# A change to a kernel

A Trainium2 kernel in raw Bass for eight cores. Each change is traced through the code before it is run; then its result is given, and at the end why.

## The inputs

From the reference program:

~~~python
D_MODEL = 2048
BATCH = 4
SEQ = 2048
DEPTH = 1
DA_HEADS = 8
DA_HEAD_DIM = 64
D_ATTN = DA_HEADS * 2 * DA_HEAD_DIM
ROPE_THETA = 500000.0
ROT_DIM = DA_HEAD_DIM // 4
Q_BLOCK = 128
D_CONV = 1024
CONV_WIDTH = 31
NORM_EPS = 1e-6
SUBLN_EPS = 1e-5
LN_EPS = 1e-5
SPLITS = (D_ATTN, D_ATTN, D_ATTN, D_ATTN, 2 * D_CONV, D_CONV, D_MODEL, D_MODEL)
D_IN = D_ATTN * 4 + 2 * D_CONV + D_CONV + 2 * D_MODEL
kernel_name = 'hybrid_diffattn_conformer_gated_merge'
def setup_inputs(seed: int = 0) -> dict:
    key = jax.random.key(seed)
    ks = jax.random.split(key, 20)
    f32 = jnp.float32
    L = DEPTH
    def nrm(k, shape, scale):
        return jax.random.normal(k, shape, f32) * scale
    return {
        'x': jax.random.normal(ks[0], (BATCH, SEQ, D_MODEL), f32),
        'norm_pre_w': 1.0 + nrm(ks[1], (L, D_MODEL), 0.01),
        'w_in': nrm(ks[2], (L, D_MODEL, D_IN), D_MODEL ** -0.5),
        'lambda_q1': nrm(ks[3], (L, DA_HEAD_DIM), 0.1),
        'lambda_k1': nrm(ks[4], (L, DA_HEAD_DIM), 0.1),
        'lambda_q2': nrm(ks[5], (L, DA_HEAD_DIM), 0.1),
        'lambda_k2': nrm(ks[6], (L, DA_HEAD_DIM), 0.1),
        'subln_w': 1.0 + nrm(ks[7], (L, 2 * DA_HEAD_DIM), 0.01),
        'w_o_attn': nrm(ks[8], (L, D_ATTN, D_MODEL), D_ATTN ** -0.5),
        'b_glu': nrm(ks[9], (L, 2 * D_CONV), 0.01),
        'w_dw': nrm(ks[10], (L, CONV_WIDTH, D_CONV), CONV_WIDTH ** -0.5),
        'b_dw': nrm(ks[11], (L, D_CONV), 0.01),
        'ln_g': 1.0 + nrm(ks[12], (L, D_CONV), 0.01),
        'ln_b': nrm(ks[13], (L, D_CONV), 0.01),
        'w_pw2': nrm(ks[14], (L, D_CONV, D_MODEL), D_CONV ** -0.5),
        'b_pw2': nrm(ks[15], (L, D_MODEL), 0.01),
        'w_out': nrm(ks[16], (L, D_MODEL, D_MODEL), D_MODEL ** -0.5),
        'norm_post_w': 1.0 + nrm(ks[17], (L, D_MODEL), 0.01),
    }
~~~

## The kernel

This version passes the check below. Parts that the changes do not touch are left out, as marked.

~~~python
import collections
import math
from contextlib import ExitStack
import numpy as np
import ml_dtypes
import concourse.bass as bass
import concourse.mybir as mybir
from concourse.bass_utils import run_bass_kernel_spmd
F32 = mybir.dt.float32
BF16 = mybir.dt.bfloat16
I32 = mybir.dt.int32
AF = mybir.ActivationFunctionType
ALU = mybir.AluOpType
AX = mybir.AxisListType
D = 2048
S = 2048
NB = 4
DIN = 11264
C_Q, C_K, C_V, C_ZA, C_GLU, C_ZC, C_GA, C_GC = 0, 1024, 2048, 3072, 4096, 6144, 7168, 9216
LAM_INIT = 0.8 - 0.6 * math.exp(-0.3 * 0)
ROPE_THETA = 500000.0
CF_BGLU, CF_BDW, CF_LNG, CF_LNB, CF_BPW2, CF_WPRE, CF_SUBLN, CF_N = 0, 16, 24, 32, 40, 56, 72, 200
CW_N = 512
CB_ID, CB_TRI, CB_P32, CB_N = 0, 128, 256, 288
FAMILY = {"glu_v": ("gluT", "gluA", "gluU"), "root_v": ("rs", "dg", "dgx"), "sumsq_v": ("s1", "s2"),
# ... lines 26 to 31 left out
COUNTED_ON = {piece: name for name, pieces in FAMILY.items() for piece in pieces}
class Book:
    def __init__(self, nc, es, sems, known=None):
        self.nc, self.es, self.sems, self.known = nc, es, sems, known
        self.now, self.at = {}, {}
    def sem(self, name):
        if name not in self.sems:
            self.sems[name] = self.es.enter_context(self.nc.semaphore(name))
        return self.sems[name]
    def step(self, name, key, by):
        assert (name,) + key not in self.at, (name, key)
        on = COUNTED_ON.get(name, name)
        self.now[on] = self.now.get(on, 0) + by
        self.at[(name,) + key] = self.now[on]
        return self.sem(on), by
    def done(self, name, *key):
        return self.step(name, key, 1)
    def landed(self, name, *key):
        return self.step(name, key, 16)
    def made(self, name, *key):
        return COUNTED_ON.get(name, name), self.known[(name,) + key] if self.known is not None else 0
class Lane:
    def __init__(self, eng, book):
        self.eng, self.book, self.passed = eng, book, {}
    def wait_ge(self, name, value):
        if value > self.passed.get(name, 0):
            self.passed[name] = value
            self.eng.wait_ge(self.book.sem(name), value)
def panel_cols():
    def rng(c, n=256):
        return list(range(c, c + n))
    def dims(c, j):
        return [c + 64 * hc + 8 * jj + d for jj in (2 * j, 2 * j + 1) for hc in range(16) for d in range(8)]
    p = [rng(C_GLU + 128 * c, 128) + rng(C_GLU + 1024 + 128 * c, 128) for c in range(8)]
    p += [rng(C_ZA + 256 * g) for g in range(4)]
    p += [dims(C_Q, j) for j in range(4)] + [dims(C_K, j) for j in range(4)]
    p += [rng(C_V), rng(C_V + 256), rng(C_ZC), rng(C_V + 512), rng(C_ZC + 256), rng(C_V + 768), rng(C_ZC + 512), rng(C_ZC + 768)]
    for k in range(8):
        p += [rng(C_GA + 256 * k), rng(C_GC + 256 * k)]
    return p
P_GLU, P_ZA, P_Q0, P_Q, P_K0, P_K, P_F = 0, 8, 12, 13, 16, 17, 28
P_V = (20, 21, 23, 25)
P_ZC = (22, 24, 26, 27)
LAST = {0: 2, 1: 2, 2: 3}
ND = 144
X0_N, X0_W = 6, 768
class Half:
    def __init__(self, half):
        self.half = half
        if half == 0:
# ... lines 82 to 97 left out
        self.nk = (self.no + self.nx) // 128
# ... lines 99 to 103 left out
        self.kg = [(self.halo + c, n, self.first + c, True) for c, n in self.fg]
        if self.nx:
            self.kg += [(c, 384, c, False) for c in (0, 384, 768)]
    def came(self, i):
        if i in self.x0:
            return [('x0%d' % d, 0) for d in self.x0[i]]
        return [('xs%d' % (i % 8), i)]
    def steps(self):
        out = []
        for si, (q0, nq) in enumerate(self.slots):
# ... lines 114 to 126 left out
class Bump:
    def __init__(self, base, at=0):
        self.base, self.at = base if isinstance(base, tuple) else (base,), at
    def bf(self, n):
        at, base, size = self.at // 2, self.base[0], self.base[0].shape[1]
        if at + n > size and len(self.base) > 1:
            at, base = max(at - size, 0), self.base[1]
            self.at = 2 * (size + at)
        self.at += 2 * n
        assert at + n <= base.shape[1]
        return base[:, at:at + n]
    def f32(self, n):
        return self.bf(2 * n).bitcast(F32)
    def skip(self, n):
        self.at += n
        return self
def memory(nc, H, ps, mem, cfs, cbs, r1a):
    NO, NH, NU, NX, HALO, NT, NK = H.no, H.nh, H.nu, H.nx, H.halo, H.nt, H.nk
    XM, FM = max(n for _, n in H.xg), max(n for _, n in H.fg)
    NG = len(H.fg)
    KG = H.kg
    half = H.half
    NA = 6
    def sb(name, cols, dt):
        return mem.enter_context(nc.sbuf_tensor("%s%d" % (name, half), [128, cols], dt))[:, :]
# ... lines 152 to 212 left out
    m.at = max(m.at, mq.at)
# ... lines 214 to 230 left out
    KT = [m.bf(128 * NK) for k in range(2)]
    QT = [m.bf(NO) for k in range(2)]
    VA = [m.bf(NK * 260).rearrange("p (m h e) -> p m h e", m=NK, h=2) for k in range(2)]
    ET = [m.bf(1024).rearrange("p (c n) -> p c n", c=2) for k in range(4)]
# ... lines 235 to 255 left out
    xs.append(mi.f32(4 * XM))
    def piece(i):
        n = H.xg[i // 4][1]
        v = x0[:, 4 * n * i:4 * n * (i + 1)] if i < 4 else xs[i % 8][:, 0:4 * n]
        return v.rearrange("p (a n) -> p a n", a=4)
# ... lines 261 to 271 left out
class Plan:
    def __init__(self, H):
        self.units = []
        self.loaded, self.panel_end = set(), {}
        self.empties = {}
        self.v_event = {}
        self.pairs = [(h,) + st for h in range(8) for st in H.steps()]
        self.takes = self.ropes = self.outs = self.scales = self.vs = 0
        self.subs = {}
        self.order(H)
    def add(self, *unit):
        self.units.append(unit)
    def panel(self, k):
        for n in range(LAST.get(k, k + 3) + 1):
            if n < P_F and n not in self.loaded:
                self.loaded.add(n)
                self.add('w', n, None, self.panel_end.get(n - 4))
    def take(self, ids, event):
        b = ids[self.takes % len(ids)]
        self.takes += 1
        freed = self.empties.get(b)
        self.empties[b] = event
        return b, freed
    def order(self, H):
        add = self.add
        NX, NT, NK, NG, KG = H.nx, H.nt, H.nk, len(H.fg), H.kg
        def own_run(i):
            add('cast', i)
            add('sq', i)
            if i % 4:
                add('sum', i - 1)
            if i % 4 == 3:
                add('sum', i)
        gnum = {}
        def glu(cc, g):
            self.panel(P_GLU + cc)
            gnum[cc, g] = len(gnum)
            add('glu', cc, g, gnum[cc, g])
            if g == 2:
                self.panel_end[cc] = ('gluP', gnum[cc, g], 0)
        def glu_ev(cc, g):
            add('glu_ev', cc, g, gnum[cc, g])
# ... lines 314 to 370 left out
        nx, NP = [0], 4 * len(H.xtg)
        def oth_run():
            if nx[0] > 0:
                add('xsum', nx[0] - 1)
                if nx[0] + 3 < NP:
                    add('xtl', nx[0] + 3, None)
            if nx[0] < NP:
                add('xcast', nx[0])
            nx[0] += 1
        glu_ev(2, 2)
        nc_ = [0]
        def next_conv():
            c = nc_[0]
            nc_[0] += 1
            add('conv', c)
            if c + 1 < 8:
                add('shift', c + 1)
                add('wd', c + 1)
        for n, (cc, g) in enumerate((cc, g) for cc in range(3, 8) for g in range(3)):
# ... lines 390 to 414 left out
        self.takes = 0
        all8 = list(range(8))
        epi = [0]
        def next_epi():
            if epi[0] < 8:
                add('ln', epi[0])
                epi[0] += 1
        def cs_scale(g):
            add('crs', g, self.scales)
            self.scales += 1
        def rope(pk, isq, g):
            self.panel(pk)
            r, o = self.ropes, self.outs
            self.ropes += 1
            self.outs += 2
            t = self.takes
            got = [self.take(all8, ('rp', r, ci)) for ci in range(2)]
            add('rope', pk, isq, g, r, o, t, got)
            self.panel_end[pk] = ('kqP', t + 1)
        def plain(pk, isq, jp, ci, g):
            self.panel(pk)
            o, t = self.outs, self.takes
            self.outs += 1
            b, freed = self.take(all8, ('ko', o))
            add('plain', pk, isq, 2 * jp + ci, ci, g, o, t, b, freed)
            self.panel_end[pk] = ('kqP', t)
# ... lines 441 to 477 left out
        self.finish(H)
    def v_group(self, H, g, ids):
        out = []
        for tiles in units(0, H.nk):
            box = {}
            def piece(c, tiles=tiles, box=box):
                if c == 0:
                    box['v'] = self.vs
                    self.vs += 1
                    event = ('vA' if H.half == 0 or self.vs % 2 else 'vD', box['v'])
                    box['b'] = self.take(ids, event)
                    for kt in tiles:
                        self.v_event[g, kt] = event
                    self.panel(P_V[g])
                self.add('v', g, box['v'], tiles, c, box['b'][0], box['b'][1])
                if c == 2 * len(tiles) - 1:
                    self.panel_end[P_V[g]] = ('vP', box['v'])
            out += [lambda c=c, piece=piece: piece(c) for c in range(2 * len(tiles))]
        return out
    def attention(self, H):
        add, pairs = self.add, self.pairs
        NS, NG, NT, NA = len(H.slots), len(H.fg), H.nt, 6
        now = {'pe': 0.0, 'dve': 0.0}
        masks, urgent, lazy, zlate, scaled = [], [], [], [], set()
        fb = [6, 7]
        self.takes = 0
        def spent(e, us):
            now[e] = (max(now['dve'], now['pe']) if e == 'dve' else now['pe']) + us
        def run_first(q):
            _, _, cost, unit = q.pop(0)
            spent('dve', cost)
            add(*unit)
            if unit[0] == 'osc' and unit[2] == NT - 1:
                scaled.add(unit[1])
        def pump():
            while now['dve'] <= now['pe'] + 1.0:
                for q in (urgent, lazy):
                    if q and q[0][1] <= now['pe']:
                        run_first(q)
                        break
                else:
                    return
        def run_zlate(flush=False):
            while zlate:
                unit = zlate.pop(0)
                add(*unit)
                if unit[0] == 'prod':
                    spent('dve', 0.6)
                if not flush:
                    return
        def run_masks(upto):
            while masks and masks[0][0] <= upto:
                add('mask', *masks.pop(0))
                spent('dve', 0.3)
        def qk(n):
            ent = pairs[n][4]
            pb = 2 * (n % 2)
            add('qk', n, (self.empties.get(pb), self.empties.get(pb + 1)))
            self.empties[pb] = self.empties[pb + 1] = ('exp', n)
            spent('pe', sum(x[2] for x in ent) / 1280.0)
            for k, (kt, qo, qn, o, masked) in enumerate(ent):
                if masked:
                    masks.append((n, k, o))
        def pv(n):
            h, si, q0, nq, ent, first, final = pairs[n]
            add('pv', n, [self.empties.get(4 + x) for x in range(nq)] if first else ())
            spent('pe', 0.16 * sum(x[2] // 128 for x in ent))
            if final:
                finalize(n, h, si, q0, nq)
        def finalize(n, h, si, q0, nq):
            fk = NS * h + si
            while urgent and urgent[0][0] <= fk - NA:
                run_first(urgent)
            while lazy and lazy[0][0] <= h - 4:
                run_first(lazy)
            add('fin', fk, n, nq)
            self.subs[fk] = nq
            for x in range(nq):
                self.empties[4 + x] = ('fin', fk)
            if H.half:
                spent('dve', 0.7)
            ready = now['pe'] + (0.0 if H.half else 2.0)
            urgent.append((fk, ready, 0.28, ('row', fk, nq)))
            urgent.append((fk, ready, 0.34, ('rowl', fk, nq)))
            urgent.append((fk, ready, 0.53, ('o0', fk, nq)))
            for sub in range(nq):
                urgent.append((fk, ready, 0.46, ('o1', fk, sub, h, q0 + sub)))
                urgent.append((fk, ready, 0.46, ('oq', fk, sub, h, q0 + sub)))
            if si == NS - 1 and h % 2:
                for j in range(13):
                    lazy.append((h - 1, ready, 0.27, ('oroot', h - 1, j, fk, nq - 1)))
                for x in (h - 1, h):
                    for i in range(NT):
                        lazy.append((h - 1, ready, 0.28, ('osc', x, i)))
        def block(n, pieces):
            run_masks(n + 1)
            for k in (n + 2, n + 3):
                if k < len(pairs):
                    qk(k)
            first = len(pieces) // 2
            if not pairs[n][6] and len(pieces) % 2:
                first += 1
            for k, share in ((n, pieces[:first]), (n + 1, pieces[first:])):
                run_zlate()
                pump()
                for piece in share:
                    piece()
                    spent('pe', 0.8)
                    pump()
                if k == n + 1:
                    run_masks(n + 2)
                pv(k)
                if pairs[k][6] and pairs[k][1] == NS - 1 and pairs[k][0] + 2 < 8:
                    add('load_head', pairs[k][0] + 2)
        def turns(h, ids):
            def turn(i0, i1):
                assert h in scaled
                b, freed = self.take(ids, ('tuA' if h % 2 else 'tuD', h, i0))
                add('turn', h, i0, i1, b, freed)
            return [lambda i0=i0: turn(i0, min(i0 + 5, NT)) for i0 in range(0, NT, 5)]
        def zc(cc, g):
            box = {}
            def piece(c):
                if c == 0:
                    box['b'] = self.take(fb, ('zt', cc, g))
                    self.panel(P_ZC[cc // 2])
                add('zc', cc, g, c, box['b'][0], box['b'][1])
                if c == 3:
                    self.panel_end[P_ZC[cc // 2]] = ('zcP', cc, g)
                    run_zlate(True)
                    add('zev', cc, g, box['b'][0])
                    spent('dve', 0.6)
                    zlate.extend((('tanh', cc, g), ('prod', cc, g)))
            return [lambda c=c: piece(c) for c in range(4)]
        assert len(pairs) % 8 == 0
        per = len(pairs) // 4
        qk(0)
        qk(1)
        for q in range(4):
            fill = []
            if q == 3:
                self.merge_panel(0)
                self.merge_panel(1)
                for k in range(2 if H.nx else 1):
                    add('wop', k, ('vP', self.vs - 1))
            shuf = [f for h in range(6) for f in turns(h, fb)]
            for what in H.fill[q]:
                if what[0] == 'v':
                    fill += self.v_group(H, what[1], fb)
                else:
                    zcu = [(cc, k) for cc in what[1:] for k in range(NG)]
                    for n, (cc, k) in enumerate(zcu):
                        fill += zc(cc, k)
                        if (cc, k) == (5, NG - 1):
                            fill.append(lambda: self.merge_panel(2))
                        if q == 3 and n >= 2:
                            for _ in range(-(-len(shuf) // (len(zcu) - n))):
                                fill.append(shuf.pop(0))
            if q == 3:
                assert not shuf
                fill.append(lambda: self.merge_panel(3))
            done, many = 0, per // 2
            spread = many - (1 if H.fill[q][-1][0] == 'v' else 0)
            for k in range(many):
                upto = min(len(fill), int(round(len(fill) * (k + 1.0) / spread)))
                block(per * q + 2 * k, fill[done:upto])
                done = upto
            assert done == len(fill)
        run_zlate(True)
        while urgent:
            run_first(urgent)
        while lazy:
            run_first(lazy)
        self.takes = 0
        self.rest = [f for h in (6, 7) for f in turns(h, [2, 6])]
    def merge_panel(self, n):
        self.add('w', P_F + n, None, self.panel_end[P_F + n - 4])
    def merge(self, H):
        add, NG = self.add, len(H.fg)
        it = 0
        for pi in range(8):
            for ci in range(2):
                for tg in range(NG):
                    if it == 0:
                        add('mhead', 0, 0, 0, 0, [self.empties[b] for b in (0, 1, 3)])
                        add('mhead', 1, 0, 0, 1, [self.empties[b] for b in (4, 5, 7)])
                        for f in self.rest:
                            f()
                        if not H.nx:
                            add('wop', 1, ('tuP', 7, 5))
                    elif it > 1:
                        add('mhead', it, pi, ci, tg, ())
                    add('mtail', it, pi, ci, tg, [self.empties[2 + 4 * it]] if it < 2 else ())
                    it += 1
            for n in (2 * pi, 2 * pi + 1):
                self.panel_end[P_F + n] = ('mH', it - 1, n % 2)
                if n + 4 < 16:
                    self.merge_panel(n + 4)
            if pi + 2 < 8:
                add('wop', pi + 2, ('mO', it - 1))
            if 2 <= pi < 6:
                add('woutA', pi - 2)
            if pi == 6:
                add('woutB', 0, ('mH', it - 1, 0))
                add('woutB', 1, ('mH', it - 1, 1))
        add('woutB', 2, ('mH', it - 1, 0))
        add('woutB', 3, ('mH', it - 1, 1))
    def finish(self, H):
        add, NT = self.add, H.nt
# ... lines 687 to 704 left out
        add('gend')
def units(n0, n1):
    return [list(range(k, min(k + 2, n1))) for k in range(n0, n1, 2)]
def bank_of(ps):
    def bank(b, n=512, off=0):
        return ps[:, 512 * b + off:512 * b + off + n]
    return bank
def panel_view(M, k):
    slot = k % 4
    return M.wring[:, 4096 * slot:4096 * (slot + 1)].rearrange("p (a n) -> p a n", a=16)
def token_tile(H, M, kt):
    if kt < H.nx // 128:
        return M.hTx[:, :, 128 * kt:128 * kt + 128]
    c = H.halo + 128 * kt - H.nx
    return M.hTo[:, :, c:c + 128]
def group_view(H, M, g):
    c, n, t0, own = H.kg[g]
    if own:
        return M.hTo[:, :, c:c + n], M.R1[:, c:c + n]
    return M.hTx[:, :, c:c + n], M.Rx[:, c:c + n]
def tiles_of(H, g):
    c, n = H.xg[g]
    return [c, c + 128, c + n - 128]
def tensor(eng, H, M, book, plan, ps):
    w, done, made = Lane(eng, book), book.done, book.made
    bank = bank_of(ps)
    NX, NT, NG = H.nx, H.nt, len(H.fg)
    pairs = plan.pairs
    def weights(k, dc):
        w.wait_ge(*made('W%d%d' % (k % 4, dc // 4), k))
    def own_tokens():
        w.wait_ge(*made('castv', 10))
        w.wait_ge(*made('casta', 11))
    def foreign_tokens():
        w.wait_ge(*made('xcastv', 4 * len(H.xtg) - 2))
        w.wait_ge(*made('xcasta', 4 * len(H.xtg) - 1))
        w.wait_ge(*made('halo', 0))
    def projection(pk, ci, g, b, freed, *event):
        wv, (tok, _) = panel_view(M, pk), group_view(H, M, g)
        n = H.kg[g][1]
        (own_tokens if H.kg[g][3] else foreign_tokens)()
        if freed:
            w.wait_ge(*made(*freed))
        for dc in range(16):
            weights(pk, dc)
            mm = eng.matmul(bank(b, n), lhsT=wv[:, dc, 128 * ci:128 * ci + 128], rhs=tok[:, dc, :], start=(dc == 0), stop=(dc == 15))
        mm.then_inc(*done(*event))
    for what, *a in plan.units:
        if what == 'cols':
            g, = a
            w.wait_ge(*made('init', 1))
            w.wait_ge(*made('sum', 4 * g + 3, 2))
            if g:
                w.wait_ge(*made('rs', g - 1, 0))
            for i, c in enumerate(tiles_of(H, g)):
                mm = eng.matmul(bank(6, 1, i), lhsT=M.So[:, c:c + 128], rhs=M.onesf[:, 0:1], start=True, stop=True)
            mm.then_inc(*done('cols', g))
        elif what == 'fac':
            g, = a
# ... lines 764 to 784 left out
        elif what == 'own_cols':
            w.wait_ge(*made('sum', 11, 2))
            w.wait_ge(*made('rs', 2, 0))
            for i in range(NT):
                c = H.halo + 128 * i
                mm = eng.matmul(bank(6, 1, i), lhsT=M.So[:, c:c + 128], rhs=M.onesf[:, 0:1], start=True, stop=True)
            mm.then_inc(*done('cols', 'own'))
        elif what == 'conv':
            cc, = a
# ... lines 794 to 820 left out
        elif what == 'stats':
            for e in a[0]:
                w.wait_ge(*made(*e))
            for k, sv, nm in ((0, M.s1, 's1'), (1, M.s2, 's2')):
                for th, (c, n) in enumerate(H.fg):
                    w.wait_ge(*made(nm, 7 * NG + th))
                    eng.matmul(bank(2 + NG * k + th, n), lhsT=M.onesf, rhs=sv[:, c:c + n], start=True, stop=True).then_inc(*done('stat', k, th))
        elif what == 'rope':
            pk, isq, g, r, o, t, got = a
# ... lines 830 to 834 left out
        elif what == 'oth_cols':
# ... lines 836 to 838 left out
            for i in range(9):
                mm = eng.matmul(bank(6, 1, i), lhsT=M.Sx[:, 128 * i:128 * i + 128], rhs=M.onesf[:, 0:1], start=True, stop=True)
            mm.then_inc(*done('cols', 'oth'))
        elif what == 'oth_spread':
            for g in range(3):
                w.wait_ge(*made('dgx', 3 * g + 2))
                w.wait_ge(*made(*a[0][g]))
                for i in range(3):
                    mm = eng.matmul(bank(7 - g, 128, 128 * i), lhsT=M.onesf, rhs=M.dgx[3 * g + i], start=True, stop=True)
                mm.then_inc(*done('spread', g))
        elif what == 'v':
            g, v, tiles, c, b, freed = a
# ... lines 851 to 877 left out
        elif what == 'pv':
# ... lines 879 to 885 left out
            for k, x in enumerate(ent):
                if x[4]:
                    w.wait_ge(*made('mask', n, k))
                w.wait_ge(*made(*plan.v_event[h // 2, x[0]]))
            todo = [(kt, (qo + 128 * x) // 128, o + 128 * x) for kt, qo, qn, o, masked in ent for x in range(qn // 128)]
            for i, (kt, sub, o) in enumerate(todo):
# ... lines 892 to 909 left out
        elif what == 'turn':
            h, i0, i1, b, freed = a
            w.wait_ge(*made('osc', h, i1 - 1))
            w.wait_ge(*made(*freed))
            for i in range(i0, i1):
                mm = eng.transpose(out=bank(b).bitcast(BF16)[:, 128 * (i - i0):128 * (i - i0) + 128], in_=M.zoz[:, i, 128 * h:128 * h + 128],
                                   identity=M.ident)
            mm.then_inc(*done('tuP', h, i0))
        elif what == 'mhead':
            it, pi, ci, tg, freed = a
# ... lines 920 to 933 left out
            w.wait_ge(*made('wop%d' % (pi % 2), pi))
            w.wait_ge(*made('prod', 7, NG - 1))
            if it >= 2:
                w.wait_ge(*made('mF2', it - 2))
# ... lines 938 to 953 left out
        elif what == 'gmm':
            i, k = a
            IT = 16 * NG
# ... lines 957 to 973 left out
def scalar(eng, H, M, book, plan, ps, io):
    w, done, made = Lane(eng, book), book.done, book.made
    bank = bank_of(ps)
    NX, NT, NG, half = H.nx, H.nt, len(H.fg), H.half
    pairs = plan.pairs
    for what, *a in plan.units:
# ... lines 980 to 991 left out
        elif what == 'sq':
# ... lines 993 to 996 left out
            if i >= 2:
                w.wait_ge(*made('sum', i - 2, 2 if (i - 2) % 4 else 1))
            eng.activation(out=M.xsq[i % 2][:, :, 0:n], in_=M.xp[i], func=AF.Square).then_inc(*done('sq', i))
        elif what == 'xcast':
# ... lines 1001 to 1016 left out
        elif what == 'oth_spread':
            for g in range(3):
                w.wait_ge(*made('spread', g))
                eng.activation(out=M.Rx[:, 384 * g:384 * g + 384], in_=bank(7 - g, 384), func=AF.Copy).then_inc(*done('Rx', g))
        elif what == 'glu_ev':
# ... lines 1022 to 1051 left out
            def banks(b):
                return ps[:, 512 * b:512 * (b + NG)].rearrange("p (g n) -> p g n", g=NG)[:, :, 0:M.FM]
# ... lines 1054 to 1068 left out
        elif what == 'v':
            g, v, tiles, c, b, freed = a
            if c == 2 * len(tiles) - 1 and (half == 0 or v % 2 == 0):
# ... lines 1072 to 1074 left out
                if g >= 2:
                    w.wait_ge(*made('pv', max(n for n, pr in enumerate(pairs) if pr[0] == 2 * g - 3)))
                for x, kt in enumerate(tiles):
                    ev = eng.activation(out=M.VA[g % 2][:, kt, :, 0:128], in_=bank(b, 256, 256 * x).rearrange("p (h e) -> p h e", h=2),
                                        func=AF.Copy, scale=M.rcol[:, kt:kt + 1])
                ev.then_inc(*done('vA', v))
        elif what == 'qk':
            n, freed = a
# ... lines 1083 to 1098 left out
        elif what == 'tanh':
            cc, g = a
            n = H.fg[g][1]
            w.wait_ge(*made('zt', cc, g))
            eng.activation(out=M.zs[:, 0:n], in_=M.zt[g % 2][:, 0:n], func=AF.Tanh, scale=0.5).then_inc(*done('tanh', cc, g))
        elif what == 'turn':
            h, i0, i1, b, freed = a
            if h % 2:
                w.wait_ge(*made('tuP', h, i0))
                eng.activation(out=M.ozT[:, h, 128 * i0:128 * i1], in_=bank(b).bitcast(BF16)[:, 0:128 * (i1 - i0)],
                               func=AF.Copy).then_inc(*done('tuA', h, i0))
        elif what == 'mtail':
            it, pi, ci, tg, freed = a
# ... lines 1112 to 1136 left out
def vector(eng, H, M, book, plan, ps):
    w, done, made = Lane(eng, book), book.done, book.made
    bank = bank_of(ps)
    NX, NT, NG, half, NU = H.nx, H.nt, len(H.fg), H.half, H.nu
    pairs = plan.pairs
    NP = 4 * len(H.xtg)
    def summed(xv, q, sv, name, i):
        eng.tensor_tensor(out=xv[:, 0:2, :], in0=xv[:, 0:2, :], in1=xv[:, 2:4, :], op=ALU.add).then_inc(*done(name, i, 0))
        w.wait_ge(*made(name, i, 0))
        if q == 0:
            eng.tensor_tensor(out=sv, in0=xv[:, 0, :], in1=xv[:, 1, :], op=ALU.add).then_inc(*done(name, i, 1))
        else:
            eng.tensor_tensor(out=sv, in0=sv, in1=xv[:, 0, :], op=ALU.add).then_inc(*done(name, i, 1))
            w.wait_ge(*made(name, i, 1))
            eng.tensor_tensor(out=sv, in0=sv, in1=xv[:, 1, :], op=ALU.add).then_inc(*done(name, i, 2))
# ... lines 1152 to 1177 left out
    for what, *a in plan.units:
# ... lines 1179 to 1210 left out
        elif what == 'cols':
            g, = a
            w.wait_ge(*made('cols', g))
            for j in range(13):
                root(j, M.rgrp[:, g, :], bank(6, 3), 3, 1024.0 / D, 1e-6, g)
# ... lines 1216 to 1222 left out
        elif what == 'own_cols':
            w.wait_ge(*made('cols', 'own'))
            for j in range(13):
                root(j, M.rcol[:, NX // 128:H.nk], bank(6, NT), NT, 1024.0 / D, 1e-6, 'own')
        elif what == 'oth_cols':
            w.wait_ge(*made('cols', 'oth'))
            for j in range(13):
                root(j, M.rcol[:, 0:9], bank(6, 9), 9, 1024.0 / D, 1e-6, 'oth')
# ... lines 1231 to 1234 left out
        elif what == 'halo':
            w.wait_ge(*made('casta', 3))
            w.wait_ge(*made('castv', 2))
            eng.tensor_copy(out=M.hTx[:, :, NX - 32:NX], in_=M.hTo[:, :, 0:32]).then_inc(*done('halo', 0))
            w.wait_ge(*made('sum', 3, 2))
            eng.tensor_copy(out=M.Sx[:, NX - 32:NX], in_=M.So[:, 0:32]).then_inc(*done('halo', 1))
        elif what == 'glu_ev':
# ... lines 1242 to 1247 left out
            w.wait_ge(*made('gluP', n, 1))
            eng.tensor_tensor(out=tg, in0=bank(2 * (n % 2) + 1, cols), in1=Rg, op=ALU.mult).then_inc(*done('gluT', n))
            w.wait_ge(*made('gluP', n, 0))
            eng.tensor_tensor(out=ta, in0=bank(2 * (n % 2), cols), in1=Rg, op=ALU.mult).then_inc(*done('gluA', n))
            w.wait_ge(*made('gluA', n))
            w.wait_ge(*made('gluS', n))
# ... lines 1254 to 1291 left out
            def grouped(v):
                return v.rearrange("p (g n) -> p g n", g=NG)
# ... lines 1294 to 1310 left out
        elif what == 'crs':
# ... lines 1312 to 1316 left out
            else:
                w.wait_ge(*made('Rx', H.kg[g][0] // 384))
            eng.tensor_tensor(out=M.crs[:, 0:2 * n].rearrange("p (a n) -> p a n", a=2), in0=M.csb[:, 0:2 * n].rearrange("p (a n) -> p a n", a=2),
                              in1=group_view(H, M, g)[1].unsqueeze(1).to_broadcast([128, 2, n]), op=ALU.mult).then_inc(*done('crs', c))
# ... lines 1321 to 1356 left out
        elif what == 'v':
            g, v, tiles, c, b, freed = a
            if c == 2 * len(tiles) - 1 and half and v % 2:
                w.wait_ge(*made('vP', v))
                if g >= 2:
                    w.wait_ge(*made('pv', max(n for n, pr in enumerate(pairs) if pr[0] == 2 * g - 3)))
                for x, kt in enumerate(tiles):
                    ev = eng.tensor_scalar(out=M.VA[g % 2][:, kt, :, 0:128], in0=bank(b, 256, 256 * x).rearrange("p (h e) -> p h e", h=2),
                                           scalar1=M.rcol[:, kt:kt + 1], scalar2=None, op0=ALU.mult)
                ev.then_inc(*done('vD', v))
        elif what == 'mask':
            n, k, o = a
            ev = M.ET[n % 4][:, :, o:o + 128]
            w.wait_ge(*made('exp', n))
            eng.tensor_tensor(out=ev, in0=ev, in1=M.tri.unsqueeze(1).to_broadcast([128, 2, 128]), op=ALU.mult).then_inc(*done('mask', n, k))
        elif what == 'fin':
            fk, n, nq = a
            if half:
                w.wait_ge(*made('pv', n))
                eng.tensor_copy(out=M.accs[fk % 6][:, 0:nq],
                                in_=ps[:, 2048:2048 + 512 * nq].rearrange("p (b c n) -> p b c n", b=nq, c=2)[:, :, :, 0:129]).then_inc(*done('fin', fk))
        elif what == 'row':
            fk, nq = a
            w.wait_ge(*made('fin', fk))
            eng.reciprocal(out=M.rsv[:, fk, 0:nq, :], in_=M.accs[fk % 6][:, 0:nq, :, 128]).then_inc(*done('row', fk))
        elif what == 'rowl':
            fk, nq = a
# ... lines 1384 to 1386 left out
            eng.tensor_scalar(out=rl, in0=rl, scalar1=M.neglam, scalar2=None, op0=ALU.mult).then_inc(*done('rowl', fk))
# ... lines 1388 to 1491 left out
    w, done, made, landed = Lane(eng, book), book.done, book.made, book.landed
# ... lines 1493 to 1524 left out
def first_x(eng, x0, sides, io):
    for d in range(X0_N):
        load = eng.dma_start(out=x0[:, X0_W * d:X0_W * (d + 1)], in_=io["xf"][128 * X0_W * d:128 * X0_W * (d + 1)].rearrange("(p n) -> p n", p=128))
        for s in sides:
            sem, by = s[2].landed('x0%d' % d, 0)
        load.then_inc(sem, by)
def first_tables(eng, cfs, cbs, sides, io):
    for out, src, name in ((cfs[:, 0:CF_N], io["cf"], 'cf'), (cbs, io["cb"], 'cb')):
        load = eng.dma_start(out=out, in_=src)
        for s in sides:
            sem, by = s[2].landed(name)
        load.then_inc(sem, by)
def sync(eng, H, M, book, plan, io):
    w, made, landed = Lane(eng, book), book.made, book.landed
    NX, NT, NG, NU = H.nx, H.nt, len(H.fg), H.nu
    ksw = io["ks"].rearrange("h (c j d) n -> j (h c) d n", c=2, j=8, d=8)
    qsw = io["qs"].rearrange("h (c j d) n -> j (h c) d n", c=2, j=8, d=8)
    def piece(base, c, n, q):
        at = (base + c) * D + 512 * n * q
        return io["xf"][at:at + 512 * n].rearrange("(p a n) -> p a n", p=128, a=4)
    def scratch(isq, j, g, o):
        c, n, t0, own = H.kg[g]
        at = t0 - H.first if isq else t0
        w.wait_ge(*made('ko', o))
        eng.dma_start(out=(qsw if isq else ksw)[j][:, :, at:at + n], in_=M.kst[o % 4][:, 0:n]).then_inc(*landed('kst%d' % (o % 4), o))
# ... lines 1550 to 1636 left out
def build_once(counts):
    nc = bass.Bass("TRN2", target_bir_lowering=False)
    def dram(name, shape, dt, kind="ExternalInput"):
        return nc.dram_tensor(name, shape, dt, kind=kind).ap()
# ... lines 1641 to 1655 left out
    with ExitStack() as es:
        ps = es.enter_context(nc.psum_tensor("ps", [128, 4096], F32))[:, :]
        cfs = es.enter_context(nc.sbuf_tensor("cfs", [128, CF_N + 2 + 17], F32))[:, :]
        cbs = es.enter_context(nc.sbuf_tensor("cbs", [128, CB_N], BF16))[:, :]
        r1a = es.enter_context(nc.sbuf_tensor("r1", [128, 34816], BF16))[:, :]
        sems, sides = {}, []
        for half in range(2):
            with ExitStack() as mem:
                H = Half(half)
                sides.append((H, memory(nc, H, ps, mem, cfs, cbs, r1a), Book(nc, es, sems, counts[half] if counts else None), Plan(H)))
        def both(eng, program):
            half = eng.value_load(half_d[0:1, 0:1])
            with eng.If(half < 1):
                program(sides[0])
            with eng.Else():
                program(sides[1])
        with nc.Block() as block:
            @block.tensor
            def _(eng):
                both(eng, lambda s: tensor(eng, s[0], s[1], s[2], s[3], ps))
            @block.scalar
            def _(eng):
                first_tables(eng, cfs, cbs, sides, io)
                both(eng, lambda s: scalar(eng, s[0], s[1], s[2], s[3], ps, io))
            @block.vector
            def _(eng):
                both(eng, lambda s: vector(eng, s[0], s[1], s[2], s[3], ps))
            @block.gpsimd
            def _(eng):
                both(eng, lambda s: gpsimd(eng, s[0], s[1], s[2], s[3], io))
            @block.sync
            def _(eng):
                first_x(eng, sides[1][1].x0, sides, io)
                both(eng, lambda s: sync(eng, s[0], s[1], s[2], s[3], io))
    return nc, [s[2].at for s in sides]
def build():
    counts = build_once(None)[1]
    return build_once(counts)[0]
def host_consts(inputs, H):
# ... lines 1695 to 1697 left out
    for g, (c, n, t0, own) in enumerate(H.kg):
# ... lines 1699 to 1701 left out
        cst[g, :, 0:2 * n] = np.tile(cs.transpose(2, 0, 1), (16, 1, 1)).reshape(128, 2 * n)
# ... lines 1703 to 1718 left out
    cb[:, CB_P32:CB_P32 + 32] = np.tile(np.eye(32), (4, 1))
    return cf, cw, cb.astype(ml_dtypes.bfloat16), cst
def feature_major(x, groups):
    out = []
    for c, n in groups:
        v = x[c:c + n].reshape(n, 4, 4, 128).transpose(1, 3, 2, 0)
        out.append(np.ascontiguousarray(v).reshape(-1))
    return np.concatenate(out)
def make_in_maps(inputs):
# ... lines 1728 to 1730 left out
    for k, cols in enumerate(panel_cols()):
# ... lines 1732 to 1741 left out
    for core in range(8):
        b = core // 2
        H = Half(core % 2)
# ... lines 1745 to 1760 left out
def kernel(**inputs):
    nc = build()
    maps = make_in_maps(inputs)
    res = run_bass_kernel_spmd(nc, maps, core_ids=list(range(8)))
    out = np.empty((NB, S, D), np.float32)
    for core in range(8):
        H = Half(core % 2)
        out[core // 2, H.first:H.first + H.no] = np.asarray(res.results[core]["out"], np.float32)[0:H.no]
    return out
~~~

## The check

Each version is built for the chip and then run in the instruction-level simulator with its race detector on. The run must end, and the outputs must be finite and agree with the reference within bounds. A version can fail by a data race, a semaphore race, a deadlock, NaN or inf, wrong values, a read of memory that it has not written, or a refusal by the build. The simulator fills memory that was never written with NaN and refuses most reads of bytes that still belong to an earlier tile.

## Change 1, to the kernel above

~~~diff
--- before.py
+++ after.py
@@ -497,51 +497,66 @@
     def attention(self, H):
         add, pairs = self.add, self.pairs
         NS, NG, NT, NA = len(H.slots), len(H.fg), H.nt, 6
-        now = {'pe': 0.0, 'dve': 0.0}
-        masks, urgent, lazy, zlate, scaled = [], [], [], [], set()
+        now = {'pe': 0.0, 'dve': 0.0, 'act': 0.0}
+        masks, urgent, lazy, zlate, scaled = [], [], [], [], {}
+        exp_at, mask_at, fin_at, v_at, free_at = {}, {}, {}, {}, {6: 0.0, 7: 0.0}
+        zt_at, tanh_at = {}, {}
         fb = [6, 7]
         self.takes = 0
-        def spent(e, us):
-            now[e] = (max(now['dve'], now['pe']) if e == 'dve' else now['pe']) + us
+        def busy(e, us, ready=0.0):
+            now[e] = max(now[e], ready) + us
+            return now[e]
         def run_first(q):
-            _, _, cost, unit = q.pop(0)
-            spent('dve', cost)
+            _, ready, cost, unit = q.pop(0)
+            end = busy('dve', cost, ready)
             add(*unit)
             if unit[0] == 'osc' and unit[2] == NT - 1:
-                scaled.add(unit[1])
-        def pump():
-            while now['dve'] <= now['pe'] + 1.0:
+                scaled[unit[1]] = end
+        def pump(until):
+            while True:
                 for q in (urgent, lazy):
-                    if q and q[0][1] <= now['pe']:
+                    if q and max(now['dve'], q[0][1]) + q[0][2] <= until:
                         run_first(q)
                         break
                 else:
                     return
         def run_zlate(flush=False):
             while zlate:
-                unit = zlate.pop(0)
-                add(*unit)
-                if unit[0] == 'prod':
-                    spent('dve', 0.6)
+                what, cc, g, n = zlate[0]
+                if what == 'tanh':
+                    tanh_at[cc, g] = busy('act', 0.14 + n / 1200.0, zt_at[cc, g] + 0.1)
+                else:
+                    ready = max(tanh_at[cc, g], zt_at[cc, g] + 1.3)
+                    if not flush and ready > now['pe'] + 0.3:
+                        return
+                    pump(ready)
+                    busy('dve', 0.07 + n / 960.0, ready)
+                add(what, cc, g)
+                zlate.pop(0)
                 if not flush:
                     return
         def run_masks(upto):
             while masks and masks[0][0] <= upto:
-                add('mask', *masks.pop(0))
-                spent('dve', 0.3)
+                n, k, o = masks.pop(0)
+                pump(exp_at[n] + 0.1)
+                add('mask', n, k, o)
+                mask_at[n] = busy('dve', 0.22, exp_at[n] + 0.1)
         def qk(n):
             ent = pairs[n][4]
+            cols = sum(x[2] for x in ent)
             pb = 2 * (n % 2)
             add('qk', n, (self.empties.get(pb), self.empties.get(pb + 1)))
             self.empties[pb] = self.empties[pb + 1] = ('exp', n)
-            spent('pe', sum(x[2] for x in ent) / 1280.0)
+            busy('pe', 0.02 + cols / 2400.0, exp_at.get(n - 2, 0.0) + 0.1)
+            exp_at[n] = busy('act', 0.1 + cols / 625.0, now['pe'] + 0.25)
             for k, (kt, qo, qn, o, masked) in enumerate(ent):
                 if masked:
                     masks.append((n, k, o))
         def pv(n):
             h, si, q0, nq, ent, first, final = pairs[n]
             add('pv', n, [self.empties.get(4 + x) for x in range(nq)] if first else ())
-            spent('pe', 0.16 * sum(x[2] // 128 for x in ent))
+            ready = max(exp_at[n], mask_at.get(n, 0.0), fin_at.get(NS * h + si - 1, 0.0) if first else 0.0) + 0.1
+            busy('pe', 0.112 * sum(x[2] // 128 for x in ent), ready)
             if final:
                 finalize(n, h, si, q0, nq)
         def finalize(n, h, si, q0, nq):
@@ -550,65 +565,93 @@
                 run_first(urgent)
             while lazy and lazy[0][0] <= h - 4:
                 run_first(lazy)
+            done = now['pe'] + 0.25
+            if H.half:
+                pump(done)
+                ready = fin_at[fk] = busy('dve', 0.1 + 0.26 * nq, done)
+            else:
+                ready = fin_at[fk] = busy('act', 0.1 + 0.2 * nq, done)
             add('fin', fk, n, nq)
             self.subs[fk] = nq
             for x in range(nq):
                 self.empties[4 + x] = ('fin', fk)
-            if H.half:
-                spent('dve', 0.7)
-            ready = now['pe'] + (0.0 if H.half else 2.0)
-            urgent.append((fk, ready, 0.28, ('row', fk, nq)))
-            urgent.append((fk, ready, 0.34, ('rowl', fk, nq)))
-            urgent.append((fk, ready, 0.53, ('o0', fk, nq)))
+            urgent.append((fk, ready, 0.27, ('row', fk, nq)))
+            urgent.append((fk, ready, 0.14, ('rowl', fk, nq)))
+            urgent.append((fk, ready, 0.2 + 0.16 * nq, ('o0', fk, nq)))
             for sub in range(nq):
                 urgent.append((fk, ready, 0.46, ('o1', fk, sub, h, q0 + sub)))
-                urgent.append((fk, ready, 0.46, ('oq', fk, sub, h, q0 + sub)))
+                urgent.append((fk, ready, 0.30, ('oq', fk, sub, h, q0 + sub)))
             if si == NS - 1 and h % 2:
                 for j in range(13):
-                    lazy.append((h - 1, ready, 0.27, ('oroot', h - 1, j, fk, nq - 1)))
+                    lazy.append((h - 1, ready, 0.28, ('oroot', h - 1, j, fk, nq - 1)))
                 for x in (h - 1, h):
                     for i in range(NT):
-                        lazy.append((h - 1, ready, 0.28, ('osc', x, i)))
+                        lazy.append((h - 1, ready, 0.265, ('osc', x, i)))
         def block(n, pieces):
             run_masks(n + 1)
+            now['pe'] += 0.19
             for k in (n + 2, n + 3):
                 if k < len(pairs):
                     qk(k)
-            first = len(pieces) // 2
-            if not pairs[n][6] and len(pieces) % 2:
-                first += 1
-            for k, share in ((n, pieces[:first]), (n + 1, pieces[first:])):
+            half, first = sum(c for c, _ in pieces) / 2.0, []
+            while pieces and sum(c for c, _ in first) + pieces[0][0] * (0.9 if pairs[n][6] else 0.5) < half + 0.01:
+                first.append(pieces.pop(0))
+            for k, share in ((n, first), (n + 1, pieces)):
                 run_zlate()
-                pump()
-                for piece in share:
-                    piece()
-                    spent('pe', 0.8)
-                    pump()
+                for cost, piece in share:
+                    piece(cost)
                 if k == n + 1:
                     run_masks(n + 2)
                 pv(k)
                 if pairs[k][6] and pairs[k][1] == NS - 1 and pairs[k][0] + 2 < 8:
                     add('load_head', pairs[k][0] + 2)
+                pump(now['pe'] - 0.5)
+        def values(g):
+            out = []
+            for c, f in enumerate(self.v_group(H, g, fb)):
+                last = c % 4 == 3 or c == 2 * H.nk - 1
+                def piece(cost, f=f, last=last, start=c % 4 == 0):
+                    f()
+                    unit = self.units[-1]
+                    busy('pe', cost, free_at[unit[5]] if start else 0.0)
+                    if last:
+                        k = len(unit[3])
+                        on = self.v_event[unit[1], unit[3][0]][0]
+                        if on == 'vD':
+                            pump(now['pe'] + 0.25)
+                        free_at[unit[5]] = busy('act' if on == 'vA' else 'dve', 0.08 + 0.33 * k, now['pe'] + 0.25)
+                out.append((0.87, piece))
+            return out
         def turns(h, ids):
-            def turn(i0, i1):
-                assert h in scaled
+            def turn(i0, i1, cost=0.0):
+                while h not in scaled:
+                    run_first(urgent if urgent else lazy)
                 b, freed = self.take(ids, ('tuA' if h % 2 else 'tuD', h, i0))
+                if ids is fb:
+                    self.takes -= 1
                 add('turn', h, i0, i1, b, freed)
-            return [lambda i0=i0: turn(i0, min(i0 + 5, NT)) for i0 in range(0, NT, 5)]
+                busy('pe', cost, max(scaled[h] + 0.1, free_at.get(b, 0.0)))
+                if h % 2 == 0:
+                    pump(now['pe'] + 0.25)
+                free_at[b] = busy('act' if h % 2 else 'dve', 0.08 * (i1 - i0) + 0.1, now['pe'] + 0.25)
+            return [(0.08 * (min(i0 + 5, NT) - i0) + 0.05, lambda cost, i0=i0: turn(i0, min(i0 + 5, NT), cost)) for i0 in range(0, NT, 5)]
         def zc(cc, g):
-            box = {}
-            def piece(c):
+            box, n = {}, H.kg[g][1]
+            def piece(c, cost):
                 if c == 0:
                     box['b'] = self.take(fb, ('zt', cc, g))
                     self.panel(P_ZC[cc // 2])
-                add('zc', cc, g, c, box['b'][0], box['b'][1])
+                b, freed = box['b']
+                add('zc', cc, g, c, b, freed)
+                busy('pe', cost, 0.0 if c else free_at[b])
                 if c == 3:
                     self.panel_end[P_ZC[cc // 2]] = ('zcP', cc, g)
                     run_zlate(True)
-                    add('zev', cc, g, box['b'][0])
-                    spent('dve', 0.6)
-                    zlate.extend((('tanh', cc, g), ('prod', cc, g)))
-            return [lambda c=c: piece(c) for c in range(4)]
+                    pump(now['pe'] + 0.25)
+                    add('zev', cc, g, b)
+                    zt_at[cc, g] = free_at[b] = busy('dve', 0.07 + n / 960.0, now['pe'] + 0.25)
+                    zlate.extend((('tanh', cc, g, n), ('prod', cc, g, n)))
+            return [(4 * (n / 2400.0 + 0.003), lambda cost, c=c: piece(c, cost)) for c in range(4)]
         assert len(pairs) % 8 == 0
         per = len(pairs) // 4
         qk(0)
@@ -623,33 +666,36 @@
             shuf = [f for h in range(6) for f in turns(h, fb)]
             for what in H.fill[q]:
                 if what[0] == 'v':
-                    fill += self.v_group(H, what[1], fb)
+                    fill += values(what[1])
                 else:
                     zcu = [(cc, k) for cc in what[1:] for k in range(NG)]
                     for n, (cc, k) in enumerate(zcu):
-                        fill += zc(cc, k)
+                        unit = zc(cc, k)
                         if (cc, k) == (5, NG - 1):
-                            fill.append(lambda: self.merge_panel(2))
+                            unit.append((0.0, lambda cost: self.merge_panel(2)))
                         if q == 3 and n >= 2:
-                            for _ in range(-(-len(shuf) // (len(zcu) - n))):
-                                fill.append(shuf.pop(0))
+                            for at in (3, 1)[:-(-len(shuf) // (len(zcu) - n))]:
+                                unit.insert(at, shuf.pop(1 if at == 3 and len(shuf) > 1 else 0))
+                        fill += unit
             if q == 3:
                 assert not shuf
-                fill.append(lambda: self.merge_panel(3))
-            done, many = 0, per // 2
+                fill.append((0.0, lambda cost: self.merge_panel(3)))
+            total, done, many = sum(c for c, _ in fill), 0.0, per // 2
             spread = many - (1 if H.fill[q][-1][0] == 'v' else 0)
             for k in range(many):
-                upto = min(len(fill), int(round(len(fill) * (k + 1.0) / spread)))
-                block(per * q + 2 * k, fill[done:upto])
-                done = upto
-            assert done == len(fill)
+                pieces = []
+                while fill and done + 0.5 * fill[0][0] <= total * (k + 1.0) / spread + 0.01:
+                    pieces.append(fill.pop(0))
+                    done += pieces[-1][0]
+                block(per * q + 2 * k, pieces)
+            assert not fill
         run_zlate(True)
         while urgent:
             run_first(urgent)
         while lazy:
             run_first(lazy)
         self.takes = 0
-        self.rest = [f for h in (6, 7) for f in turns(h, [2, 6])]
+        self.rest = [f for h in (6, 7) for _, f in turns(h, [2, 6])]
     def merge_panel(self, n):
         self.add('w', P_F + n, None, self.panel_end[P_F + n - 4])
     def merge(self, H):
@@ -662,7 +708,7 @@
                         add('mhead', 0, 0, 0, 0, [self.empties[b] for b in (0, 1, 3)])
                         add('mhead', 1, 0, 0, 1, [self.empties[b] for b in (4, 5, 7)])
                         for f in self.rest:
-                            f()
+                            f(0.0)
                         if not H.nx:
                             add('wop', 1, ('tuP', 7, 5))
                     elif it > 1:
~~~

### Trace

1. Hunks in order.
 - Clock model: `now` gains `'act'`; `scaled` becomes a dict; new dicts `exp_at, mask_at, fin_at, v_at, free_at, zt_at, tanh_at`. Only Python numbers.
 - `run_first`, `pump(until)`: choose the order of DVE units from `urgent` and `lazy`.
 - `run_zlate`: entries carry `n`; `prod` can be put off.
 - `run_masks`, `qk`, `pv`: `pump` ahead of a mask; new costs.
 - `finalize`: `fin` is added after a `pump(done)`; new costs on the queued units.
 - `block`, `values`, `turns`, `zc`: fill pieces are (cost, function); turns give their `takes` back; banks 6 and 7.
 - Fill loop: turns go inside a zc unit; pieces are split by cost.
 - `self.rest` and `merge`: `f(0.0)`, banks 2 and 6.

2. Turn banks. `self.takes -= 1` follows `self.take(ids, ...)`. Could a turn land in the bank an open zc accumulates into? Let zc piece 0 take bank 6, so `takes` is 1. The turn inserted at index 1 takes `fb[1]` = 7, freed by the previous zc's `zt`, and `takes` returns to 1. A turn at index 3 takes 7 again, freed by the first turn's `tuD`/`tuA`. The next zc takes 7, freed by the second turn's event. `self.empties[b] = event` in `take` carries each link, and the open bank 6 is untouched. The suspicion is refuted.

3. Turn order. Inserting at 3 pops index 1, then inserting at 1 pops index 0, so the list [c0, t0, c1, c2, t1, c3] results. With a single insert, `pop(1 ...)` takes t1 and leaves t0 for later. Does that break a count? Every wait names `(h, i0)` through `made`, and the second build takes its value from the first build's `at`. The last turns, for heads 6 and 7, stay in order in `self.rest`. A swapped pair costs nothing in correctness.

4. `while h not in scaled: run_first(urgent if urgent else lazy)`. Could both queues be empty, so that `pop(0)` raises? Turns in the fill are for heads 0 to 5 and are used in q = 3 only. The pairs are listed head by head, so each quarter holds two heads, and head 5's last `finalize` falls at the end of q = 2. Its `osc` units are then queued or already run. For heads 6 and 7 the two `while` flushes run before `self.rest` is built. No exception.

5. `run_zlate`. Can `zs` or `zw` be overwritten while a put-off `prod` still has to read it? Each zc's piece 3 calls `run_zlate(True)` before `add('zev', ...)`, and the final `run_zlate(True)` runs before `merge`. At most one tanh/prod pair is outstanding. `tanh_at[cc, g]` is set when the tanh entry is taken, which precedes its prod in the list. Both keys exist, and the flush closes it.

6. `mask` and `fin`. `exp_at[n]` is written in `qk(n)` before that pair's masks are appended, so the lookup in `run_masks` succeeds. `fin` of half 1 now follows `pump(done)`. The ring `accs[fk % 6]` is still kept by `while urgent and urgent[0][0] <= fk - NA: run_first(urgent)`, which comes before it. No DVE unit already queued needs a later fin.

7. `values`. The unit index `unit[5]` is the bank of `('v', g, v, tiles, c, b, freed)`: index 0 is 'v', 1 g, 2 v, 3 tiles, 4 c, 5 b. `unit[1], unit[3][0]` give the key of `v_event`. `self.panel` adds its 'w' unit before the 'v', and `self.units[-1]` is the 'v'. With two tiles c runs 0 to 3, so `c % 4 == 3` marks the last; for odd `nk` the flat index `2 * H.nk - 1` does. Indices agree.

8. Priority in `pump`. The queue entries of one odd head's last slot are pushed together: `row`, `rowl`, `o0`, then `o1`, `oq` for each sub in `urgent`, and `('oroot', h - 1, j, fk, nq - 1)` and `osc` in `lazy`. The old test was `q and q[0][1] <= now['pe']`. Both queues carry the same `ready` for the same fk, and ready times rise along `urgent`. Whenever such an oroot was eligible, every older or equal urgent entry was eligible too, and `urgent` came first in `(urgent, lazy)`. So an oroot never overtook its own slot's oq.

9. The new test is `max(now['dve'], q[0][1]) + q[0][2] <= until`, which includes the entry's cost. Can a cheap oroot pass where the urgent head does not fit? The costs are row 0.27, rowl 0.14, o0 0.2 + 0.16·nq, o1 0.46, oq 0.30, and oroot 0.28. Take nq = 2 with DVE free at `ready`, and let W be `until` minus `ready`.
 - Urgent sums: 0.27, 0.41, 0.93, 1.39, 1.69, 2.15, 2.45.
 - W = 0.80: row and rowl run to 0.41. o0 would end at 0.93, above 0.80. The loop moves to `lazy`, where oroot ends at 0.69, so it is added.
 - W = 1.30: after o0 at 0.93, o1 would end at 1.39 and does not fit. oroot ends at 1.21 and is added.
 - W = 2.00: after the first oq at 1.69, the second o1 would end at 2.15. oroot ends at 1.97 and is added.
 - W = 0.60: neither fits, and the order is kept.
 In all three bad cases `run_first(lazy)` places oroot ahead of `('oq', fk, 1, ...)`. No line of `pump` compares the lazy entry's fk with the urgent head's fk.

10. What oroot needs. The vector body of `oroot`, `oq` and `osc` is left out. The printed unit hands it `fk, nq - 1`, the exact key of the last `oq` of that head pair; the earlier roots wait on the column sums they read (`w.wait_ge(*made('cols', g))`). All these costs are charged to `'dve'` in `run_first`, so oq and oroot are evidently instructions of one VectorE queue. The Trainium skill's PSUM page states that VectorE's queue is strict FIFO. A wait in it for an increment that a later instruction of the same queue makes is never met.

11. Is such a W met? `pump` is called with many unrelated limits: `exp_at[n] + 0.1`, `now['pe'] - 0.5` after each pv, `now['pe'] + 0.25` before a zev, a vD, half 1's fin or the event of an even head's turn, and `ready` in `run_zlate`. For nq = 2, about 0.62 µs of the 2.45 µs of urgent work is a cutoff that lets oroot pass; for nq = 1 (sums 0.27, 0.41, 0.77, 1.23, 1.53) about 0.28 of 1.53. Heads 1, 3 and 5 in both halves give six queues, each cut one or more times. Head 7 is last, and the flush `while urgent` comes before `while lazy`. An older lazy backlog could shield oroot, but at head 1 `lazy` is empty beforehand. The slots and fill are in left-out lines, so no single W can be fixed; across the cutoffs, one bad W is likely.

12. Follow-on. With oroot stopped on DVE, the `oq` behind it never issues, nor do the following masks; `pv` waits on `('mask', n, k)` on TensorE, and half 1's `fin` never comes. Everything stops in that half.

13. Weighing. Banks, turn order, zlate, fin and the index changes all closed. The one fault left is that cost-aware `pump` lets an oroot overtake the oq it needs. It hangs VectorE in program order, independently of timing, once the plan is so ordered. What stays uncertain is whether the modelled numbers hit a bad window, which left-out `steps` and fill decide. The forecast is a hang.

Verdict before the run: it deadlocks (chance of passing: 32 in 100).

### Result

The version deadlocked.

~~~text
DeadlockException: Deadlock detected!
simulate(): machine quiescent with 5 timeline(s) still parked — deadlock:
  Core 0: DVE waits for an instruction of its own.
  The program has branches, so an instruction said to be still to come may never run.
  Core 0: DVE is stuck at I-23904 (EventSemaphore, just before kernel.py:1201): head_v (Sem197) is 48 and must be >= 52. DVE I-23912 (TensorScalarPtr, kernel.py:1442) would add 1, but comes 8 instructions after this wait, on the same engine; 159 more instructions would add to it.
  Core 0: PL is stuck at I-25503 (EventSemaphore, just before kernel.py:1562): zc_v (Sem149) is 3 and must be >= 5. DVE I-23911 (TensorScalarPtr, kernel.py:1471) would add 1, but comes 7 instructions after I-23904, where DVE is stuck; 28 more instructions would add to it.
  Core 0: ACT is stuck at I-19727 (EventSemaphore, just before kernel.py:1135): qk (Sem141) is 54 and must be >= 55. PE I-13141 (Matmult, kernel.py:921) would add 1, but comes 13 instructions after I-13128, where PE is stuck; 137 more instructions would add to it.
  Core 0: PE is stuck at I-13128 (EventSemaphore, just before kernel.py:941): fin (Sem145) is 8 and must be >= 9. DVE I-23917 (TensorCopy, kernel.py:1422) would add 1, but comes 13 instructions after I-23904, where DVE is stuck; 23 more instructions would add to it.
  Core 0: SP is stuck at I-26220 (EventSemaphore, just before kernel.py:1656): qk (Sem141) is 54 and must be >= 72. PE I-13141 (Matmult, kernel.py:921) would add 1, but comes 13 instructions after I-13128, where PE is stuck; 137 more instructions would add to it.
~~~

## Trying a fix

Step 9 found this fault. DVE waits for head_v 52 at 48, while I-23912, 8 instructions later on DVE, would add the next count. `fin` at 8 is the end of head 1, likely with four `o1`/`oq` units overtaken. `pump` must hold `lazy` behind its own pair's `urgent` entries.

~~~diff
--- before.py
+++ after.py
@@ -516,4 +516,6 @@
             while True:
                 for q in (urgent, lazy):
+                    if q is lazy and lazy and urgent and urgent[0][0] < NS * (lazy[0][0] + 2):
+                        continue
                     if q and max(now['dve'], q[0][1]) + q[0][2] <= until:
                         run_first(q)
~~~

A lazy entry with key h - 1 belongs to a pair whose last fk is NS * (h + 1) - 1, so the new test holds it until that slot's urgent work is in the plan. The `continue` still reaches the loop's `else`, so `pump` ends. Lazy units may still fall between the units of a later slot, where a left-out body might share scratch. Deferred `prod` units are a smaller risk. A pass is more likely than not. Chance of passing: 80 in 100.

The patched version passed the check.

The patched version passed, so the wait that DVE could not meet is gone; it was not run on a chip. The patch cures the fault: `pump` no longer adds a pair's `oroot` before its last `oq`. It gives up only filling a gap with `lazy` work of a pair whose `urgent` units are still queued. That four `o1`/`oq` units had been overtaken rests on left-out lines.

## Why change 1 failed

The deciding rule is the one that the Trainium skill's PSUM page states: VectorE's queue is strict FIFO. A chip would therefore hang too, whatever the timing. Before the change `pump` compared ready times only, with `urgent` first. An `oroot` shares its slot's ready time, so whenever it was eligible its own `o1` and `oq` units were eligible too and went first.

The trace in hindsight. The forecast was right, for the right cause; step 9 decided it, and its cutoff W = 1.30 fits the four missing counts.

Step 11 is false in "about 0.62 µs of the 2.45 µs": the windows are 0.24 + 0.18 + 0.02 + 0.18 + 0.02 = 0.64, the two slivers lying before each `oq` (0.30 against 0.28).

Step 10 took the left-out wait of `oroot` from its `fk, nq - 1`. The result settles that DVE waits for its own later increment, and it settles step 11's doubt whether a bad cutoff occurs. Step 12's stopped `fin` is confirmed: PE stands at 8 of 9. The patched version's pass shows that no second fault lay behind this one in what the check runs.

To carry over. When a planner that orders one in-order engine's units starts testing a unit's cost against a limit, check whether a cheaper unit of a lower-priority queue can pass a costlier one whose result it waits for.
